# A change to a kernel

A Trainium2 kernel in raw Bass. Each change is traced through the code before it is run; then its result is given, and at the end why.

## The inputs

From the reference program:

~~~python
D_MODEL = 2048
BATCH = 1
SEQ = 512
DEPTH = 2
GRID_W = 64
HEAD_DIM = 128
A_HEADS = 8
A_KV_HEADS = 2
B_HEADS = 4
B_Q_LORA = 512
B_KV_LORA = 256
B_NOPE = 128
B_ROPE = 64
B_V = 128
C_HEADS = 4
WIN_ROWS = 8
WIN_COLS = 16
D_MIX = A_HEADS * HEAD_DIM + B_HEADS * B_V + C_HEADS * HEAD_DIM
Q_BLOCK = 128
ROPE_THETA = 10000.0
NORM_EPS = 1e-6
IN_SPLITS = (
    A_HEADS * HEAD_DIM,
    A_KV_HEADS * HEAD_DIM,
    A_KV_HEADS * HEAD_DIM,
    A_HEADS * HEAD_DIM,
    B_Q_LORA,
    B_KV_LORA,
    B_ROPE,
    B_HEADS * B_V,
    C_HEADS * HEAD_DIM,
    C_HEADS * HEAD_DIM,
    C_HEADS * HEAD_DIM,
    C_HEADS * HEAD_DIM,
)
D_IN = sum(IN_SPLITS)
D_MIX_2 = D_MODEL
EPS = 1e-6
SWA_HEAD_DIM = 64
SWA_HEADS = D_MIX_2 // 2 // SWA_HEAD_DIM
SWA_KV_HEADS = 4
SWA_GROUP = SWA_HEADS // SWA_KV_HEADS
SWA_WIDTH = SWA_HEADS * SWA_HEAD_DIM
SWA_KV_WIDTH = SWA_KV_HEADS * SWA_HEAD_DIM
WINDOW = 128
ROT_DIM = SWA_HEAD_DIM // 4
ROPE_THETA_2 = 500000.0
SG_GROUPS = 8
def setup_inputs(seed=0):
    out = dict(first_inputs(seed))
    for name, value in second_inputs(seed + 1).items():
        if name != "x":
            out[name + "_2"] = value
    return out
def setup_inputs(seed=0):
    import zlib
    import numpy as np
    out = dict(_drawn_inputs(seed))
    spreads = {}
    factors = {'b_mod_2': 4.894,
     'g_post_2': 4.7,
     'swa_sinks_2': 37.338,
     'sg_b_2': 4.845,
     'sg_ln_g_2': 8.0,
     'sg_ln_b_2': 47.18,
     'gla_b_gate_2': 6.691,
     'gla_norm_g_2': 5.774}
    for name, (base, spread) in spreads.items():
        noise = np.random.default_rng([zlib.crc32(name.encode()), seed]).standard_normal(out[name].shape)
        drawn = base * np.exp(spread * noise) if base else spread * noise
        out[name] = __import__('jax').numpy.asarray(drawn.astype(out[name].dtype))
    for name, factor in factors.items():
        out[name] = (out[name] * factor).astype(out[name].dtype)
    return out
~~~

## The kernel

This version passes the check below. Parts that the changes do not touch are left out, as marked.

~~~python
from contextlib import ExitStack
import numpy as np
import concourse.bass as bass
from concourse import mybir
F32 = mybir.dt.float32
F32R = mybir.dt.float32r
I32 = mybir.dt.int32
ALU = mybir.AluOpType
ACT = mybir.ActivationFunctionType
AX = mybir.AxisListType
P = 128
SEQ = 512
TT = SEQ // P
DM = 2048
KC = DM // P
PW = 512
ND = KC // 2
RS, RH = 4, 3
NOUT = DM // PW
NIN, NIN2 = 12, 11
NINS = NIN, NIN2
NP, NP2 = NIN + NOUT, NIN2 + NOUT
NPS = NP, NP2
NSET, NSET2 = NP + 4, NP2 + 4
OSQ, RES, XSQ = 16, 32, 36
EPS = 1e-6
HD = 128
A_H, A_KV, B_H, C_H = 8, 2, 4, 4
B_Q, B_KV, B_NOPE, B_ROPE, B_V = 512, 256, 128, 64, 128
GRID_W = 64
DIN1 = 5952
A_Q0, A_KV0, A_G0, B_CQ0, B_CKV0, B_G0, C_Q0 = 0, 1024, 1536, 2560, 3072, 3392, 3904
B_CKV_W = B_KV + B_ROPE
LEAD = 2
SC_A, SC_B, SC_C = HD ** -0.5, (B_NOPE + B_ROPE) ** -0.5, HD ** -0.5
Y_B, Y_C = 1024, 1536
UNITS = 64
RPB_R, RPB_C = 15, 31
RPB_P = 2 * GRID_W - 1
GM = 14
MASKED = -1e30
S_H, S_KV, S_D, ROT = 16, 4, 64, 16
S_SC = S_D ** -0.5
# ... lines 44 to 58 stand in the diff
UNIT_AT = {}
for first, steps in ((U_B, unit_steps(51, 16)), (U_C, unit_steps(83, 16))):
    UNIT_AT.update({s: first + i for i, s in enumerate(steps)})
for h in range(A_H):
    steps = unit_steps(AQ_JOBS[h] + 1, 4, True)
    UNIT_AT.update({s: U_A + 4 * h + i for i, s in enumerate(steps)})
    AQ_JOBS.append(steps[-1] + (1 if steps[-1] % KC < KC - 2 else 3))
J_CQ, J_QPE, J_QN, J_CKV, J_KN, J_VB, J_QPT, J_AK, J_AQ = 1, 5, 9, 13, 16, 20, 24, 28, 30
JOB_AT = {}
for first, steps in ((J_CQ, (32, 32, 33, 33)), (J_QPE, (34, 34, 35, 35)), (J_QN, (36, 37, 38, 39)),
                     (J_CKV, (39, 39, 40)), (J_KN, (41, 41, 42, 42)), (J_VB, (43, 43, 44, 44)),
                     (J_QPT, (45, 45, 46, 46)), (J_AK, (117, 118)), (J_AQ, AQ_JOBS[0:A_H])):
    for i, s in enumerate(steps):
        JOB_AT.setdefault(s, []).append(first + i)
CQ_AT, QROPE_AT, CKV_AT = 18, 37, 33
G_LOAD_AT, G_MASK_AT = 74, {79: 0, 80: 1, 85: 2, 89: 3}
A_LOAD_AT, AK_AT, AQ_AT = 105, 107, (115, 131)
def branch(u):
    if u < U_C:
        return "B", u // TT, u % TT
    if u < U_A:
        return "C", (u - U_C) // TT, u % TT
    return "A", (u - U_A) // TT, u % TT
DUOS, QUADS = 2 * S_H, S_H // 2
K_AT = 2
QUAD_AT = {4 + 5 * g: g for g in range(QUADS)}
DUO_AT = {5 + 5 * (d // 4) + d % 4: d for d in range(DUOS)}
TURN_LAG, PV_LAG = 2, 4
GELU_AT = {(18 if n < TT else 22) + 3 * n: n for n in range(2 * TT)}
STATS_AT = {36 + 3 * t: t for t in range(TT)}
AGGR_AT, LN_AT = 46, 51
LOGIT_AT, SGT_AT, SGM_AT, CUM_AT = 51, 53, 56, 57
# ... lines 91 to 102 left out
    def __init__(self, sem, per, credit=0):
        self.sem, self.per, self.credit = sem, per, credit
        self.made = 0
    def at(self, blk, l, n):
        return l * self.per[blk] + (self.credit + n + (2 * self.per[0] if blk else 0))
# ... lines 108 to 156 left out
def build(nc, io, only_first=False):
    with ExitStack() as ctx:
# ... lines 159 to 222 left out
        def view(first, *shape, of=zone):
            size = int(np.prod(shape))
            names = "abcd"[:len(shape)]
            v = of[:, first:first + size]
# ... lines 227 to 261 left out
        lin_done = count("lin_done", NP * TT, NP2 * TT, credit=1)
        lin_free = [count(f"lin_free{t}", NP, NP2, credit=1) for t in range(TT)]
# ... lines 264 to 279 left out
        x_new = count("x_new", TT, credit=TT)
# ... lines 281 to 320 left out
        mod_landed = [count(f"mod_landed{s}", 16 * NIN * KC // 2, 0) for s in range(2)]
        mod_used = count("mod_used", NIN * KC, 0, credit=2)
        mod_added = count("mod_added", NIN * KC, 0)
        mod_sum = count("mod_sum", NIN, 0, credit=2)
        mod_ev = count("mod_ev", NIN, 0, credit=1)
        mod_row = count("mod_row", 16 * NIN, 0, credit=1)
# ... lines 327 to 464 left out
        def _(sp):
# ... lines 466 to 473 left out
            def in_set(blk, l, w, col, width=PW, first=0):
                for j in range(first, ND):
                    double(blk, l, w, j, ("w_in", "w_in_2")[blk], col, width)
            def out_set(blk, l, w, p, first=0, last=ND):
                for j in range(first, last):
# ... lines 479 to 481 left out
            def rows_in(first, src):
                n = src.shape[-1] // P
                sp.dma_start(rows[first:first + n, :], src.rearrange("o (k p) -> (o k) p", p=P)).then_inc(small_in.sem, 16)
# ... lines 485 to 521 left out
            for l in range(2):
# ... lines 523 to 527 left out
                in_set(0, l, 0, B_CQ0, first=4 if l == 0 else 0)
                in_set(0, l, 1, B_CKV0, B_CKV_W)
                for t in range(TT):
                    sp.wait_ge(lin_free[t].sem, lin_free[t].at(0, l, 0))
# ... lines 532 to 549 left out
                out_set(0, l, NIN + 2, NIN, 0, LEAD)
# ... lines 551 to 553 left out
                out_set(0, l, NIN + 2, NIN, LEAD)
# ... lines 555 to 592 left out
        def _(pe):
            ALL = tuple((t, t) for t in range(TT))
            def weights(blk, l, w, use, banks=ALL, width=PW, n0=None, ahead=None, at={}, side=None, turned=False):
                for j in range(ND):
                    pe.wait_ge(lo_done.sem, lo_done.at(blk, l, w * ND + j + 1))
                    c = cell(blk, l, w, j) % RH
                    for a in range(2):
                        k = 2 * j + a
                        hi_w, lo_w = whi[:, c, a, 0:width], wlo[:, c, a, 0:width]
                        if n0 is not None:
                            pe.wait_ge(xp_free.sem, xp_free.at(blk, l, n0 + k + 1))
                        if ahead is not None and k + 4 < KC:
                            ahead(k + 4)
                        for b, t in banks:
                            if k == 0:
                                pe.wait_ge(lin_free[b].sem, lin_free[b].at(blk, l, use))
                            out = LIN[b][:, 0:width]
                            if turned:
                                hi_x, lo_x = act_hi[:, k, :], act_lo[:, k, :]
                                pe.matmul(out, lo_w[:, tok(t)], hi_x, start=(k == 0), stop=False)
                                pe.matmul(out, hi_w[:, tok(t)], hi_x, start=False, stop=False)
                                mm = pe.matmul(out, hi_w[:, tok(t)], lo_x, start=False, stop=(k == KC - 1))
                            else:
                                hi_x, lo_x = act_hi[:, k, tok(t)], act_lo[:, k, tok(t)]
                                pe.matmul(out, hi_x, lo_w, start=(k == 0), stop=False)
                                pe.matmul(out, hi_x, hi_w, start=False, stop=False)
                                mm = pe.matmul(out, lo_x, hi_w, start=False, stop=(k == KC - 1))
                            if k == KC - 1:
                                mm.then_inc(lin_done.sem, 1)
                            if a == 1 and (b, t) == banks[-1] and j < ND - 1:
                                mm.then_inc(w_used.sem, 1)
                        if k in at:
                            at[k]()
                        if side is not None:
                            side(l, use * KC + k)
# ... lines 628 to 636 left out
                    pe.wait_ge(gated.sem, gated.at(blk, l, k + TT))
                pe.wait_ge(xp_free.sem, xp_free.at(blk, l, 2 * KC + k + 1 - 4))
                r = (k + KC // 2) % KC if blk == 0 else k
                for t in range(TT):
                    tr = pe.transpose(XP[k % 4][:, tok(t)], Y[:, t, tok(r)], ident[:, :])
                tr.then_inc(xp_done.sem, 1)
            def four(turns, k):
                def go():
                    for i in range(4):
                        turns(k + i)
                return go
            def x_ahead(blk, l, h):
                def turns(k):
                    turns_x(blk, l, h, k)
                return {6 + k // 2: four(turns, k) for k in range(0, KC, 4)}
            HALF_BANKS = [[((2 * i, 2 * h), (2 * i + 1, 2 * h + 1)) for i in range(2)] for h in range(2)]
            def layer_start(blk, l, widths, side=None):
                if (blk, l) == (0, 0):
                    for k in range(4):
                        turns_x(0, 0, 0, k)
                    weights(0, 0, 0, 0, HALF_BANKS[0][0], n0=0, ahead=lambda k: turns_x(0, 0, 0, k))
                    pe.wait_ge(boot_dve, 1)
                else:
                    weights(blk, l, 0, 0, HALF_BANKS[0][0], n0=0)
                weights(blk, l, 1, 0, HALF_BANKS[0][1], widths[1], at=x_ahead(blk, l, 1))
                weights(blk, l, 2, 1, HALF_BANKS[1][0], n0=KC)
                weights(blk, l, 3, 1, HALF_BANKS[1][1], widths[1], side=side)
            def layer_end(blk, l):
                n, to = NPS[blk], after(blk, l)
                for i in range(2):
                    weights(blk, l, n + i, n - 2, HALF_BANKS[0][i])
# ... lines 668 to 678 stand in the diff
            def job0(blk, l, n, at=6):
                pe.wait_ge(job_ev.sem, job_ev.at(blk, l, 0))
                pe.wait_ge(small_in.sem, small_in.at(blk, l, 16 * (3, 6)[blk]))
                apart(pe)
                pe.transpose(bank[at][:, 0:n], rows[0:n, :], ident[0:n, 0:n]).then_inc(job_done.sem, 1)
            def job(l, n):
                kind, parts, width, dst, scale = job_of(n)
                if n == J_CQ:
                    pe.wait_ge(prep.sem, prep.at(0, l, CQ_READY + 1))
                if n == J_QPE:
                    pe.wait_ge(b_in.sem, b_in.at(0, l, 48))
                    pe.wait_ge(job_ev.sem, job_ev.at(0, l, J_QPE))
                if n == J_QPT:
                    pe.wait_ge(prep.sem, prep.at(0, l, QPE_READY + 1))
                if n == J_CKV:
                    pe.wait_ge(prep.sem, prep.at(0, l, CKV_READY + 1))
                if n == J_KN:
                    pe.wait_ge(job_ev.sem, job_ev.at(0, l, J_KN))
                if n == J_AK:
                    pe.wait_ge(prep.sem, prep.at(0, l, AK_READY + 1))
                    pe.wait_ge(exp_done.sem, exp_done.at(0, l, U_A))
                if n == J_AQ:
                    pe.wait_ge(job_ev.sem, job_ev.at(0, l, J_AQ))
                if n in (J_AQ, J_AQ + 4):
                    pe.wait_ge(prep.sem, prep.at(0, l, AQ_READY + 1 + (n - J_AQ) // 4))
                if n > J_AQ:
                    pe.wait_ge(exp_done.sem, exp_done.at(0, l, U_A + 4 * (n - J_AQ) - 1))
                if J_CQ + 2 <= n < J_AK:
                    pe.wait_ge(job_ev.sem, job_ev.at(0, l, n - 1))
                apart(pe)
                if kind == "turn":
# ... lines 710 to 712 left out
                    for r, (lhs, rhs) in enumerate(parts):
                        mm = pe.matmul(job_bank(n)[:, 0:width], lhs, rhs, start=(r == 0), stop=(r == len(parts) - 1))
                mm.then_inc(job_done.sem, 1)
            def score(l, u):
                br, h, t = branch(u)
                if u == U_B:
                    pe.wait_ge(job_ev.sem, job_ev.at(0, l, J_AK))
                if br == "A" and t == 0:
                    pe.wait_ge(job_ev.sem, job_ev.at(0, l, J_AQ + h + 1))
                if u >= 2:
                    pe.wait_ge(exp_done.sem, exp_done.at(0, l, u - 1))
                parts = score_parts(br, h, t)
                for r, (lhs, rhs) in enumerate(parts):
                    mm = pe.matmul(bank[4 + u % 2][:, :], lhs, rhs, start=(r == 0), stop=(r == len(parts) - 1))
                mm.then_inc(score_done.sem, 1)
            def turn(l, u):
                pe.wait_ge(exp_done.sem, exp_done.at(0, l, u + 1))
                if u >= 1:
                    pe.wait_ge(pt_done.sem, pt_done.at(0, l, u))
                for kt in range(TT):
                    mm = pe.transpose(bank[6][:, tok(kt)], probs[:, u % 2, tok(kt)], ident[:, :])
                mm.then_inc(turn_done.sem, 1)
            def pv(l, u, sums):
                br, h, t = branch(u)
                pe.wait_ge(pt_done.sem, pt_done.at(0, l, u + 1))
                if u >= 1:
                    pe.wait_ge(fin_done.sem, fin_done.at(0, l, u))
                pe.wait_ge(mod_ev.sem, mod_ev.at(0, l, sums))
                for kt in range(TT):
                    mm = pe.matmul(bank[7][:, 0:HD], probsT[:, u % 2, tok(kt)], values(br, h, kt),
                                   start=(kt == 0), stop=(kt == TT - 1))
# ... lines 744 to 754 stand in the diff
                    job(l, n)
                if s in UNIT_AT:
                    score(l, UNIT_AT[s])
            def mod_row_sum(l, p):
                pe.wait_ge(mod_added.sem, mod_added.at(0, l, (p + 1) * KC))
                pe.wait_ge(mod_ev.sem, mod_ev.at(0, l, p))
                for i in range(PW // P):
                    mm = pe.matmul(MSUM[:, i:i + 1], macc[:, p % 2, tok(i)], ones[:, 0:1], start=True, stop=True)
                mm.then_inc(mod_sum.sem, 1)
            pe.sem_inc(w_used.sem, w_used.credit)
            pe.sem_inc(mod_sum.sem, mod_sum.credit)
            pe.sem_inc(lin_done.sem, lin_done.credit)
            pe.sem_inc(turn_done.sem, turn_done.credit)
            pe.sem_inc(pv_done.sem, pv_done.credit)
            pe.wait_ge(boot_pool, 7)
            pe.wait_ge(boot_dma, 16)
            job0(0, 0, 2 * KC + 6, at=3)
            for l in range(2):
                layer_start(0, l, (PW, B_CKV_W), side1)
                for p in range(2, NIN):
                    at = {}
# ... lines 776 to 788 stand in the diff
                    pe.wait_ge(prep.sem, prep.at(1, l, S_READY + 1))
                    pe.wait_ge(job_ev.sem, job_ev.at(1, l, J_CG + 1))
                    apart(pe)
                for t in range(TT):
                    mm = pe.transpose(bank[4 + c][:, tok(t)], kv_s[:, t, tok(c)], ident[:, :])
                mm.then_inc(job_done.sem, 1)
            def swa_queries(l, g):
                if g == 0:
                    pe.wait_ge(job_ev.sem, job_ev.at(1, l, J_K + 1))
                else:
                    pe.wait_ge(exp_done.sem, exp_done.at(1, l, 4 * g))
                for t in range(TT):
                    mm = pe.transpose(bank[4][:, tok(t)], q_s[:, t, tok(g)], ident[:, :])
                mm.then_inc(job_done.sem, 1)
            def swa_scores(l, d):
                g = d // 4
                if d % 4 == 0:
                    pe.wait_ge(job_ev.sem, job_ev.at(1, l, J_Q + g + 1))
                if d >= 2:
                    pe.wait_ge(exp_done.sem, exp_done.at(1, l, d))
                for i in range(2):
                    for e in range(2):
                        n, ks, cols_ = units_of(d + e)[i]
                        half = slice(e * S_D, (e + 1) * S_D)
                        mm = pe.matmul(bank[4 + e][:, cols_], qT_s[half, g % 2, tok(n)],
                                       kT_s[half, g // 4, ks[0] * P:(ks[-1] + 1) * P], start=True, stop=True)
                mm.then_inc(score_done.sem, 1)
            def swa_turn(l, d):
                pe.wait_ge(exp_done.sem, exp_done.at(1, l, d + 1))
                if d >= 1:
                    pe.wait_ge(pt_done.sem, pt_done.at(1, l, d))
                for kt in range(duo_width(d) // P):
# ... lines 821 to 889 left out
            def chunk_state(l, c):
                t, half = c // 2, slice(c % 2 * CHUNK, (c % 2 + 1) * CHUNK)
                if c == 0:
                    pe.wait_ge(ge_done.sem, ge_done.at(1, l, 2))
                    for i in range(TT):
                        pe.wait_ge(lin_free[i].sem, lin_free[i].at(1, l, 7))
# ... lines 896 to 993 left out
            for l in range(2):
                layer_start(1, l, (PW, PW))
                weights(1, l, 4, 2)
# ... lines 997 to 1000 left out
                for p in range(SIDE0, NIN2):
                    at = {}
                    if p == NIN2 - 1:
                        def y_ahead():
# ... lines 1005 to 1007 left out
                        at[14] = y_ahead
                    weights(1, l, p + 2, p, side=side, at=at)
                weights(1, l, NIN2 + 2, NIN2, n0=2 * KC, ahead=lambda k: turns_y(1, l, k))
                weights(1, l, NIN2 + 3, NIN2 + 1)
                layer_end(1, l)
        @block.scalar
        def _(act):
# ... lines 1015 to 1080 left out
            def take_copy(dst, width=PW, blk=0, tiles=(0, 2)):
                def go(l, p):
                    for t in tiles:
                        act.wait_ge(lin_done.sem, lin_done.at(blk, l, p * TT + t + 1))
                        act.activation(dst(t, p), LIN[t][:, 0:width], ACT.Copy).then_inc(lin_free[t].sem, 1)
# ... lines 1086 to 1101 left out
            def take_turned(dst, scale):
                def go(l, p):
                    for t in range(TT):
                        act.wait_ge(lin_done.sem, lin_done.at(0, l, p * TT + t + 1))
                        act.activation(dst[:, t, :], LIN[t][:, :], ACT.Copy, scale=scale).then_inc(lin_free[t].sem, 1)
                return go
            def take_latents(l, h, i):
                for b in ((0,), (2, 3))[i]:
# ... lines 1110 to 1112 left out
                    act.activation(dst, LIN[b][:, 0:dst.shape[-1]], ACT.Copy).then_inc(lin_free[b].sem, 1)
            def take_heads(l, h, i):
                act.wait_ge(lin_done.sem, lin_done.at(1, l, h * TT + 2 * i + 1))
                act.activation(heads_of(q_s[:, 2 * h, i * PW:(i + 1) * PW]), heads_from(LIN[2 * i]), ACT.Copy)\
                   .then_inc(lin_free[2 * i].sem, 1)
            def mod_row_out(l, p):
                act.wait_ge(mod_sum.sem, mod_sum.at(0, l, p + 1))
                act.wait_ge(mod_row.sem, mod_row.at(0, l, 16 * p))
                act.activation(mrow[:, :], MSUM[:, 0:PW // P], ACT.Copy).then_inc(mod_ev.sem, 1)
                act.wait_ge(mod_ev.sem, mod_ev.at(0, l, p + 1))
                act.dma_start(mod_dram[bass.ds(l, 1), bass.ds(p * PW, PW)].rearrange("o (i c) -> c (o i)", c=P), mrow[:, :],
                              allow_slow_non_contiguous=True).then_inc(mod_row.sem, 16)
            def x_save(blk, l, t):
                act.wait_ge(x_new.sem, x_new.at(blk, l, t + 1 - TT))
# ... lines 1127 to 1133 left out
            def normalise(blk, l, h, c):
                act.wait_ge(xrs_done.sem, xrs_done.at(blk, l, h + 1))
                part = slice(c * DM // 2, (c + 1) * DM // 2)
                for t in (2 * h, 2 * h + 1):
                    act.activation(xs(blk, t)[:, part], Y[:, t, part], ACT.Copy, scale=rs[:, XSQ + t:XSQ + t + 1])\
                       .then_inc(x_norm.sem, 1)
            def turned_x(blk, l, h):
                def go(k):
                    act.wait_ge(xp_done.sem, xp_done.at(blk, l, KC * h + k + 1))
                    x = XP[k % 4][:, 0:SEQ // 2]
                    if blk == 0:
                        act.activation(act_hi[:, k, half(h)], x, ACT.Copy, scale=cols[:, k:k + 1]).then_inc(xp_hi.sem, 1)
                        return
                    act.wait_ge(xp_free.sem, xp_free.at(1, l, KC * h + k + 1 - 2))
                    mod = dict(scale=cols[:, k:k + 1], bias=cols[:, KC + k:KC + k + 1])
                    act.activation(turn_tmp[:, k % 2, half(h)], x, ACT.Identity, **mod)
                    act.activation(act_hi[:, k, half(h)], x, ACT.Identity, **mod).then_inc(xp_hi.sem, 1)
                return go
            def turned_y(blk, l):
                def go(k):
                    act.wait_ge(xp_done.sem, xp_done.at(blk, l, 2 * KC + k + 1))
                    act.activation(act_hi[:, k, :], XP[k % 4][:, :], ACT.Copy, scale=0.5).then_inc(xp_hi.sem, 1)
                return go
            def resolve(blk, l):
                def between(j):
                    if j in (5, 7):
                        x_square(blk, l, 2 + (j - 5) // 2)
                return dict(between=between, turned=turned_x(0, 0, 0) if (blk, l) == (0, 0) else None)
            def settle(blk, l):
                def between(j):
                    if j in (5, 7) and after(blk, l):
# ... lines 1165 to 1172 stand in the diff
                def between(j):
                    if j in (2, 3):
                        normalise(blk, l, h, j - 2)
                    if j == 5 and h == 0:
                        act.wait_ge(job_ev.sem, job_ev.at(blk, l, 1))
                    if j >= 5:
                        four(go, 4 * (j - 5))
                return dict(between=between, ahead=lambda: four(go, 12))
            def begin(blk, l, w):
                def between(j):
                    if j == 3:
                        cg_high(l)
                    sines(l)(j)
                return dict(between=between) if blk == 1 and w == 3 else {}
            def exp(l, u):
                br, h, t = branch(u)
                act.wait_ge(max_done.sem, max_done.at(0, l, u + 1))
                if u >= 2:
                    act.wait_ge(turn_done.sem, turn_done.at(0, l, u - 1))
                kw = dict(bias=nmx[:, u % 4, 1:2])
                if br == "A":
                    kw["scale"] = rsq[:, t, h:h + 1]
                elif br == "C":
                    kw["scale"] = -1.0
                act.activation(probs[:, u % 2, :], bank[4 + u % 2][:, :], ACT.Exp, accum_out=sm[:, u % 4:u % 4 + 1], **kw)\
                   .then_inc(exp_done.sem, 1)
            def take_turn(l, u):
                act.wait_ge(turn_done.sem, turn_done.at(0, l, u + 1))
                if u >= 2:
                    act.wait_ge(pv_done.sem, pv_done.at(0, l, u - 1))
                act.activation(probsT[:, u % 2, :], bank[6][:, :], ACT.Copy).then_inc(pt_done.sem, 1)
            def load_bias(l):
                act.wait_ge(g_built.sem, g_built.at(0, l, 16 * 2 * C_H))
                act.wait_ge(fin_done.sem, fin_done.at(0, l, U_C))
                apart(act)
                act.dma_start(gmask[:, :], io["near_mask"]).then_inc(g_in.sem, 16)
                for i, at in enumerate((ZT, ZV)):
                    act.dma_start(view(at, 2 * GM * GRID_W),
                                  g_dram[bass.ds(l, 1), :, 2 * i:2 * i + 2].rearrange("o p h m k -> (o p) (h m k)"))\
                       .then_inc(g_in.sem, 16)
            def load_tables(l):
                act.wait_ge(fin_done.sem, fin_done.at(0, l, U_A))
                apart(act)
                act.dma_start(view(ZT, 2 * TT * HD), io["rope_a"].rearrange("p a t d -> p (a t d)")).then_inc(a_in.sem, 16)
                for n, name in enumerate(("a_q_norm", "a_k_norm")):
                    src = io[name][bass.ds(l, 1), :]
                    act.dma_start(gains_a[:, n, :], src.broadcast_to([P, HD])).then_inc(a_in.sem, 16)
            def query_squares(l, half):
                if half == 0:
                    act.wait_ge(prep.sem, prep.at(0, l, AK_READY + 1))
                else:
                    act.wait_ge(prep.sem, prep.at(0, l, AQ_READY + 1))
                for t in range(TT):
                    act.wait_ge(lin_free[t].sem, lin_free[t].at(0, l, 7 + half))
# ... lines 1227 to 1234 stand in the diff
                    exp(l, UNIT_AT[s])
                if s == G_LOAD_AT:
                    load_bias(l)
                if s == A_LOAD_AT:
                    load_tables(l)
                if s in AQ_AT:
                    query_squares(l, AQ_AT.index(s))
            def take_out_tile(blk, l, p, t, b):
                n, q = out_index(blk, p, t), p - NINS[blk]
                if osq_done.at(blk, l, n - 1) > 0:
                    act.wait_ge(osq_done.sem, osq_done.at(blk, l, n - 1))
                act.wait_ge(lin_done.sem, lin_done.at(blk, l, NINS[blk] * TT + n + 1))
                spare = gate_tmp1[t % 2] if blk == 0 else (mprod, junk)[t % 2][:, :]
                c = OSQ + t * NOUT + q
                act.activation(spare, LIN[b][:, :], ACT.Square, accum_out=ss[:, c:c + 1]).then_inc(osq_done.sem, 1)
            def take_out_half(blk, l, h, i):
                for b in (2 * i, 2 * i + 1):
                    take_out_tile(blk, l, NPS[blk] - 2 + i, 2 * h + b % 2, b)
            def take_out_all(blk):
                def go(l, p):
                    for t in range(TT):
                        take_out_tile(blk, l, p, t, t)
                return go
            act.sem_inc(exp_done.sem, exp_done.credit)
            act.sem_inc(mod_ev.sem, mod_ev.credit)
            act.sem_inc(ajob_ev.sem, ajob_ev.credit)
            act.sem_inc(mod_row.sem, mod_row.credit)
            act.sem_inc(pt_done.sem, pt_done.credit)
            def sines(l):
                def go(j):
                    if j == 5:
# ... lines 1266 to 1290 left out
            def gelu_square(l, n):
                if n % TT == 0:
                    for t in range(TT):
                        act.wait_ge(lin_free[t].sem, lin_free[t].at(1, l, SIDE0 + n // TT + 1))
# ... lines 1295 to 1341 left out
                    k = DECAY_AT[s]
                    act.wait_ge(ge_done.sem, ge_done.at(1, l, k + 1))
                    take_decays(l, 5 + k, k % 2)
                g = LEVEL.index(s) if s in LEVEL else -1
                if 0 <= g < 4 * (LEVELS + 1):
                    act.wait_ge(gt_done.sem, gt_done.at(1, l, g + 1))
                    if g >= 2:
                        act.wait_ge(gs_done.sem, gs_done.at(1, l, g - 1))
                    act.activation(qkT[:, g % 2, :, :].rearrange("p w n -> p (w n)"), TURNB[:, :], ACT.Copy)\
                       .then_inc(gte_done.sem, 1)
            act.wait_ge(job_done.sem, job_done.at(0, 0, 1))
            act.wait_ge(job_ev.sem, job_ev.at(0, 0, 1))
            act.activation(ctmp[:, :], bank[3][:, KC + 6:2 * KC + 6], ACT.Tanh, scale=0.5).then_inc(boot_act, 1)
            for t in range(2):
                x_square(0, 0, t)
            for c in range(2):
                normalise(0, 0, 0, c)
            for j in range(LEAD):
                split_hi(0, 0, 0, j)
            act.wait_ge(job_ev.sem, job_ev.at(0, 0, 1))
            four(turned_x(0, 0, 0), 0)
            for l in range(2):
                layer_start(0, l, take_latents, side1)
                panel(0, l, 2, take_turned(qT_c, -SC_C), side=side1)
                panel(0, l, 3, take_turned(kT_c, 1.0), side=side1)
                panel(0, l, 4, take_copy(lambda t, p: v_c[:, t, :], tiles=range(TT)), side=side1)
                panel(0, l, 5, take_copy(lambda t, p: kv_a[:, t, :], tiles=range(TT)), side=side1)
                act.wait_ge(x_saved.sem, x_saved.at(0, l, 16 * TT))
                for p in range(6, 8):
                    panel(0, l, p, take_copy(lambda t, p: Y[:, t, (p - 6) * PW:(p - 5) * PW], tiles=range(TT)), side=side1)
                turned = turned_y(0, l)
                for p in range(8, NIN):
# ... lines 1374 to 1380 stand in the diff
                layer_start(1, l, take_heads)
                panel(1, l, 2, take_copy(lambda t, p: kv_s[:, t, :], blk=1))
                act.wait_ge(sink_in.sem, sink_in.at(1, l, 16))
                act.wait_ge(x_saved.sem, x_saved.at(1, l, 16 * TT))
                panel(1, l, 3, take_copy(lambda t, p: u_g(t), blk=1, tiles=range(TT)), side=side)
                panel(1, l, 4, take_copy(lambda t, p: v_g[:, t, :], blk=1, tiles=range(TT)), side=side)
                panel(1, l, 5, take_copy(lambda t, p: qk_g[:, t, :, :].rearrange("p w n -> p (w n)"), blk=1, tiles=range(TT)), side=side)
                panel(1, l, 6, take_copy(lambda t, p: vv_g[:, t, :], blk=1, tiles=range(TT)), side=side)
                turned = turned_y(1, l)
                for p in range(7, NIN2):
                    panel(1, l, p, take_tanh(1), side=side, ahead=(lambda: four(turned, 0)) if p == NIN2 - 1 else None)
                panel(1, l, NIN2, take_out_all(1), turned=turned)
                panel(1, l, NIN2 + 1, take_out_all(1))
                layer_end(1, l)
            for t in (2, 3):
                x_save(1, 2, t)
        @block.vector
        def _(dve):
            def split_lo(blk, l, w, j, width=PW):
                c = cell(blk, l, w, j)
                dve.wait_ge(hi_done.sem, hi_done.at(blk, l, w * ND + j + 1))
                used, n = ring_free(blk, w, j)
                dve.wait_ge(used.sem, used.at(blk, l, n))
                dve.tensor_tensor(wlo[:, c % RH, :, 0:width], stage[:, c % RS, :, 0:width],
                                  whi[:, c % RH, :, 0:width].bitcast(F32), ALU.subtract).then_inc(lo_done.sem, 1)
            def run(blk, l, w, width=PW, then=None, between=None, turned=None, ahead=None, take=None, side=None, s0=0):
                for j in range(LEAD, ND):
                    split_lo(blk, l, w, j, width)
                    if turned:
                        turned(2 * j)
                        turned(2 * j + 1)
                    if between:
# ... lines 1413 to 1464 left out
            def take_copy(dst, width=PW, blk=0):
                def go(l, p):
                    for t in (1, 3):
                        dve.wait_ge(lin_done.sem, lin_done.at(blk, l, p * TT + t + 1))
                        dve.tensor_copy(dst(t, p), LIN[t][:, 0:width]).then_inc(lin_free[t].sem, 1)
                return go
            def take_latents(l, h, i):
                if i == 0:
                    dve.wait_ge(lin_done.sem, lin_done.at(0, l, h * TT + 2))
                    dve.tensor_copy(cq_b[:, 2 * h + 1, :], LIN[1][:, :]).then_inc(lin_free[1].sem, 1)
            def take_heads(l, h, i):
                dve.wait_ge(lin_done.sem, lin_done.at(1, l, h * TT + 2 * i + 2))
                dve.tensor_copy(heads_of(q_s[:, 2 * h + 1, i * PW:(i + 1) * PW]), heads_from(LIN[2 * i + 1]))\
                   .then_inc(lin_free[2 * i + 1].sem, 1)
            def take_gate(blk):
                def go(l, p):
# ... lines 1481 to 1483 left out
                    def gate(t):
                        dve.wait_ge(tanh_done.sem, tanh_done.at(blk, l, (p - GATE0[blk]) * TT + t + 1))
                        dve.scalar_tensor_tensor(out=tmp(t), in0=tmp(t), scalar=1.0, in1=LIN[t][:, :], op0=ALU.add, op1=ALU.mult)\
                           .then_inc(lin_free[t].sem, 1)
                    def apply(t):
                        y = Y[:, t, col:col + PW]
                        dve.wait_ge(lin_free[t].sem, lin_free[t].at(blk, l, p + 1))
# ... lines 1491 to 1550 left out
            def residual(blk, l, t):
                to = (after(blk, l) or (1, 1))[0]
                dve.wait_ge(end_in.sem, end_in.at(blk, l, 16 * (t + 1)))
                for b in range(TT):
                    dve.wait_ge(lin_free[b].sem, lin_free[b].at(blk, l, NPS[blk] - 1 + t // 2))
                dve.scalar_tensor_tensor(out=Y[:, t, :], in0=Y[:, t, :], scalar=rs[:, RES + t:RES + t + 1], in1=xs(to, t),
                                         op0=ALU.mult, op1=ALU.add).then_inc(x_new.sem, 1)
# ... lines 1558 to 1656 left out
            def take_out_tile(blk, l, p, t, b):
                n, q = out_index(blk, p, t), p - NINS[blk]
                dve.wait_ge(osq_done.sem, osq_done.at(blk, l, n + 1))
                dve.tensor_tensor(Y[:, t, q * PW:(q + 1) * PW], LIN[b][:, :],
                                  view(gain_at[blk] + q * PW, PW), ALU.mult).then_inc(lin_free[b].sem, 1)
# ... lines 1662 to 1679 left out
            def latent_squares(l, x, width, h):
                first = 2 if width == B_KV else 0
                for b in (first, first + 1):
                    dve.wait_ge(lin_free[b].sem, lin_free[b].at(0, l, h + 1))
# ... lines 1684 to 1717 left out
            def key_sums(l):
                for t in range(TT):
                    dve.wait_ge(lin_free[t].sem, lin_free[t].at(0, l, 6))
# ... lines 1721 to 1768 left out
            def side1(l, s):
                if s - UNIT_PV in UNIT_AT:
                    finish(l, UNIT_AT[s - UNIT_PV])
                for n in JOB_AT.get(s, ()):
                    take_job(l, n)
                if s in UNIT_AT:
                    row_max(l, UNIT_AT[s])
# ... lines 1776 to 1810 left out
            for c in lin_free:
                dve.sem_inc(c.sem, c.credit)
            for c in (xp_free, job_ev, fin_done, x_new):
# ... lines 1814 to 1858 left out
            def rope_queries(l):
                for t in range(TT):
                    dve.wait_ge(lin_free[t].sem, lin_free[t].at(1, l, 2))
                dve.wait_ge(rot_done.sem, rot_done.at(1, l, 2))
                swa_rope(l, q_s, S_H, PP).then_inc(dve_link.next(), 1)
            def rope_keys(l):
                for t in range(TT):
                    dve.wait_ge(lin_free[t].sem, lin_free[t].at(1, l, SIDE0))
# ... lines 1867 to 1945 left out
            def soft_start(l):
# ... lines 1947 to 1949 left out
                for t in range(TT):
                    dve.wait_ge(lin_free[t].sem, lin_free[t].at(1, l, 6))
# ... lines 1952 to 2126 left out
            for l in range(2):
# ... lines 2128 to 2131 left out
                for p in range(8, NIN):
                    panel(0, l, p, take_gate(0), side=side1, ahead=(lambda: four(turned, 0)) if p == NIN - 1 else None)
# ... lines 2134 to 2136 left out
                panel(0, l, NIN, take_out_all(0), between=gain_landed, turned=turned)
                panel(0, l, NIN + 1, take_out_all(0))
# ... lines 2139 to 2164 left out
        def _(pool):
# ... lines 2166 to 2172 left out
            pool.dma_start(rpb_pad[0:2 * C_H * RPB_R, 48:48 + RPB_C],
                           io["c_rpb"].rearrange("l h r c -> (l h r) c")).then_inc(boot_rpb, 16)
            pool.wait_ge(boot_dve, 2)
            def mod_load(l, p, k):
                pool.wait_ge(mod_used.sem, mod_used.at(0, l, p * KC + k + 1 - 2))
                src = io["w_mod_2"][bass.ds(l, 1), k * P:(k + 1) * P, bass.ds(p * PW, PW)]
                pool.dma_start(wmod[:, k % 2, :], src.rearrange("o p n -> (o p) n")).then_inc(mod_landed[k % 2].sem, 16)
            def mod_panel(l, p, ring):
                mod_load(l, p, 0)
                for k in range(KC):
                    m = p * KC + k
                    if k + 1 < KC:
                        mod_load(l, p, k + 1)
                    pool.wait_ge(mod_landed[k % 2].sem, mod_landed[k % 2].at(0, l, 16 * (p * (KC // 2) + k // 2 + 1)))
                    if k == 0:
                        pool.wait_ge(mod_sum.sem, mod_sum.at(0, l, p - 1))
                    apart(pool)
                    pool.tensor_scalar(mprod[:, :], wmod[:, k % 2, :], csil[:, k:k + 1], 0.0, ALU.mult, ALU.add)\
                        .then_inc(mod_used.sem, 1)
                    pool.wait_ge(mod_used.sem, mod_used.at(0, l, m + 1))
                    apart(pool)
                    if k == 0:
                        pool.tensor_copy(macc[:, ring, :], mprod[:, :]).then_inc(mod_added.sem, 1)
                    else:
                        pool.tensor_tensor(macc[:, ring, :], macc[:, ring, :], mprod[:, :], ALU.add).then_inc(mod_added.sem, 1)
                    pool.wait_ge(mod_added.sem, mod_added.at(0, l, m + 1))
            def bias_tiles(l):
                for h in range(C_H):
                    for rr in range(2):
                        src = bass.AP(tensor=rpb_dram.tensor,
                                      offset=((l * C_H + h) * RPB_R + 1 - rr) * RPB_P + GRID_W - 1,
                                      ap=[[RPB_P, GM], [-1, GRID_W], [1, GRID_W]])
# ... lines 2205 to 2211 stand in the diff
                    pool.wait_ge(boot_rpb, 16)
                    pool.dma_start(rpb_dram, rpb_pad[0:2 * C_H * RPB_R, :]).then_inc(boot_rpb, 16)
                    pool.wait_ge(boot_rpb, 32)
                bias_tiles(l)
                mod_panel(l, 1, 1)
                with pool.Fori(1, NIN // 2) as half:
                    for ring in range(2):
                        mod_panel(l, 2 * half + ring, ring)
            with pool.Fori(0, 2) as l:
                one = bass.ds(l, 1)
                pool.wait_ge(fin_done.sem, fin_done.at(1, l, DUOS))
                apart(pool)
                pool.wait_ge(gelu_dve.sem, gelu_dve.at(1, l, 4 * TT))
                apart(pool)
                def spread(dst, src, landed):
                    pool.dma_start(dst, src.broadcast_to([P, src.shape[-1]])).then_inc(landed.sem, 16)
                for i in range(2):
                    pool.dma_start(gate_w[i * G_RANK:(i + 1) * G_RANK, :], io["gla_w_gate_up_2"][one].rearrange("o r n -> (o r) n"))\
                        .then_inc(gate_in.sem, 16)
                spread(gate_b, io["gla_b_gate_2"][one, :], gate_in)
                pool.dma_start(sg_wt, io["sg_w_2"][one].rearrange("o g t s -> t (o g) s")).then_inc(sg_in.sem, 16)
                spread(ln_g, io["sg_ln_g_2"][one, :], sg_in)
                spread(ln_b, io["sg_ln_b_2"][one, :], sg_in)
                pool.dma_start(gmasks, io["gla_masks"]).then_inc(sg_in.sem, 16)
                pool.dma_start(gsum, io["gla_sums"]).then_inc(gla_in.sem, 16)
                spread(gla_g[:, :], io["gla_norm_g_2"][one, :], gla_in)
                for g in range(4 * (LEVELS + 1)):
                    pr, level, i = g // (2 * LEVELS + 2), g // 2 % (LEVELS + 1), g % 2
                    if level == 0:
                        continue
                    n = pr * 12 + (level - 1) * 2 + i
# ... lines 2243 to 2266 left out
~~~

## The check

Each version is built for the chip and then run in the instruction-level simulator with its race detector on. The run must end, and the outputs must be finite and agree with the reference within bounds. A version can fail by a data race, a semaphore race, a deadlock, NaN or inf, wrong values, a read of memory that it has not written, or a refusal by the build. The simulator fills memory that was never written with NaN and refuses most reads of bytes that still belong to an earlier tile.

## Change 1, to the kernel above

~~~diff
--- before.py
+++ after.py
@@ -44,15 +44,15 @@
 SG_G, SG_C = 8, 64
 G_H, G_DK, G_DV, G_RANK, CHUNK = 4, 64, 128, 16, 64
 LEVELS = 6
-MOD_AT = {2: 0, 3: 1, 4: 2, 5: 3, 6: 4, 7: 5, 8: 6, 9: 7, 10: 8, 11: 9, 13: 10, 14: 11}
 CUM, TAIL = LEVELS, LEVELS + 1
 SIDE0, CG0, Z0 = 3, 3584, 3600
 GATE0 = 8, 7
 U_B, U_C, U_A = 0, 16, 32
-UNIT_TURN, UNIT_PV, ROW_SUM = 2, 4, 4
+UNIT_TURN, UNIT_PV = 2, 4
+SUM_AT = {44: 0, 58: 1, 70: 2, 82: 3, 97: 4, 109: 5, 121: 6, 134: 7, 147: 8, 160: 9, 173: 10, 186: 11}
 GATED_STEPS = (2, 3, 4, 5, 6, 7, 8, 9, 10, 12, 14)
 def unit_steps(first, n, gates=False):
-    free = [s for s in range(first, first + 3 * n) if (s + UNIT_PV) % KC not in (ROW_SUM, ROW_SUM + 1)
+    free = [s for s in range(first, first + 3 * n) if s + UNIT_PV not in SUM_AT and s + UNIT_PV - 1 not in SUM_AT
             and (s < GATE0[0] * KC or not gates or s % KC in GATED_STEPS)]
     return free[:n]
 AQ_JOBS = [124]
@@ -668,11 +668,7 @@
                 at = {}
                 if to:
                     at[2] = lambda: job0(*to, (KC + 6, 88)[to[0]])
-                if blk == 0:
-                    at[4] = lambda: mod_row_sum(l, MOD_AT[NP - 2])
                 weights(blk, l, n + 2, n - 1, HALF_BANKS[1][0], at=at)
-                if blk == 0:
-                    pe.wait_ge(mod_ev.sem, mod_ev.at(0, l, NIN))
                 if to:
                     pe.wait_ge(job_ev.sem, job_ev.at(*to, 1))
                 weights(blk, l, n + 3, n - 1, HALF_BANKS[1][1], at=x_ahead(*to, 0) if to else {})
@@ -744,11 +740,11 @@
                 mm.then_inc(pv_done.sem, 1)
             def side1(l, s):
                 p, k = s // KC, s % KC
-                if k == ROW_SUM and p in MOD_AT:
+                if s in SUM_AT:
                     pe.wait_ge(fin_done.sem, fin_done.at(0, l, sum(a + UNIT_PV < s for a in UNIT_AT)))
-                    mod_row_sum(l, MOD_AT[p])
+                    mod_row_sum(l, SUM_AT[s])
                 if s - UNIT_PV in UNIT_AT:
-                    pv(l, UNIT_AT[s - UNIT_PV], sum(p_ * KC + ROW_SUM <= s for p_ in MOD_AT))
+                    pv(l, UNIT_AT[s - UNIT_PV], sum(a <= s for a in SUM_AT))
                 if s - UNIT_TURN in UNIT_AT:
                     turn(l, UNIT_AT[s - UNIT_TURN])
                 for n in JOB_AT.get(s, ()):
@@ -776,13 +772,13 @@
                     if p == NIN - 1:
                         def y_ahead():
                             pe.wait_ge(fin_done.sem, fin_done.at(0, l, UNITS))
-                            pe.wait_ge(mod_ev.sem, mod_ev.at(0, l, 10))
+                            pe.wait_ge(mod_ev.sem, mod_ev.at(0, l, NIN))
                             for k in range(4):
                                 turns_y(0, l, k)
-                        at[12] = y_ahead
+                        at[13] = y_ahead
                     weights(0, l, p + 2, p, side=side1, turned=p in (2, 3), at=at)
                 weights(0, l, NIN + 2, NIN, n0=2 * KC, ahead=lambda k: turns_y(0, l, k))
-                weights(0, l, NIN + 3, NIN + 1, at={4: lambda: mod_row_sum(l, MOD_AT[NIN + 1])})
+                weights(0, l, NIN + 3, NIN + 1)
                 layer_end(0, l)
             def swa_keys(l, c):
                 if c == 0:
@@ -1165,8 +1161,6 @@
                         x_square(*after(blk, l), (j - 5) // 2)
                     elif j in (5, 7):
                         x_save(1, 2, (j - 5) // 2)
-                    if j == 6 and blk == 0:
-                        mod_row_out(l, MOD_AT[NP - 2])
                 return dict(between=between)
             def turn_half(blk, l, h):
                 go = turned_x(blk, l, h)
@@ -1227,8 +1221,8 @@
                     act.activation(tmp_a[:, t, :], Y[:, t, half * PW:(half + 1) * PW], ACT.Square).then_inc(aq_sq.sem, 1)
             def side1(l, s):
                 p, k = s // KC, s % KC
-                if k == ROW_SUM and p in MOD_AT:
-                    mod_row_out(l, MOD_AT[p])
+                if s in SUM_AT:
+                    mod_row_out(l, SUM_AT[s])
                 if s - UNIT_TURN in UNIT_AT:
                     take_turn(l, UNIT_AT[s - UNIT_TURN])
                 if s in UNIT_AT:
@@ -1374,7 +1368,6 @@
                     panel(0, l, p, take_tanh(0), side=side1, ahead=(lambda: four(turned, 0)) if p == NIN - 1 else None)
                 panel(0, l, NIN, take_out_all(0), turned=turned)
                 panel(0, l, NIN + 1, take_out_all(0))
-                mod_row_out(l, MOD_AT[NIN + 1])
                 layer_end(0, l)
             act.wait_ge(mod_row.sem, mod_row.at(0, 2, 0))
             for l in range(2):
@@ -2205,7 +2198,7 @@
                         pool.dma_start(g_dram[l, rr * GRID_W:(rr + 1) * GRID_W, h].rearrange("c m k -> m c k"), src)\
                             .then_inc(g_built.sem, 16)
             for l in range(2):
-                pool.wait_ge(x_new.sem, x_new.at(0, l, -2))
+                pool.wait_ge(lin_free[3].sem, lin_free[3].at(0, l, 1))
                 apart(pool)
                 mod_panel(l, 0, 0)
                 if l == 0:
~~~

### Trace

1. The hunks, in order.
 - Constants: `MOD_AT` and `ROW_SUM` go. `SUM_AT` gives the twelve row sums absolute steps 44 to 186. `unit_steps` now excludes steps relative to `SUM_AT`, so `UNIT_AT`, `AQ_JOBS` and `JOB_AT` move.
 - PE `layer_end`: a row sum (MSUM, `macc`) and the `mod_ev` NIN wait go.
 - PE `side1`: the sum is keyed by `s`; `pv`'s `sums` argument is recounted.
 - PE last gate panel: `y_ahead` waits for `mod_ev` NIN instead of 10 and moves from `at[12]` to `at[13]`. The `at` on NIN+3 goes.
 - Scalar `settle`: a `mod_row_out` goes.
 - Scalar `side1`: keyed by `SUM_AT`.
 - Scalar main loop: one `mod_row_out` goes.
 - Pool: the wait on `x_new` becomes one on `lin_free[3]`, ahead of `mod_panel` (`wmod`, `mprod`, `macc`).

2. Names. `ROW_SUM` and `MOD_AT` are removed. Their printed users in PE `layer_end`, PE `side1`, the NIN+3 call, scalar `settle`, scalar `side1` and the scalar loop are all edited. Of the schedule constants, the printed vector `side1` uses only `UNIT_AT`, `JOB_AT` and `UNIT_PV`. Whether a left-out line still uses them is not visible. `SUM_AT` is defined before `unit_steps` is called. No stale name is found.

3. Does every sum have a PE step? `side` gets `use * KC + k`. `layer_start` runs it with use 1 (steps 16 to 31), and the panels p = 2..11 run steps 32 to 191. First, 44 is p = 2, k = 12; middle, 109 is p = 6, k = 13; last, 186 is p = 11, k = 10. The values 0 to 11 each occur once in increasing order, so `mod_sum` rises in panel order. The removed sums for panels 10 and 11 are replaced by 173 and 186. Closed.

4. MSUM shares a bank with `pv`, as `pe.wait_ge(mod_ev.sem, mod_ev.at(0, l, sums))` suggests. At s = 58, `mod_row_sum(l, 1)` first waits for `fin_done` of the units with a + 4 < 58: 51, 52 and 53, so 3. It also waits for `mod_ev.at(0, l, 1)`, the evacuation of sum 0. Later `pv` calls count `sum(a <= s for a in SUM_AT)`, here 2, so they wait for that sum's `mod_ev`. The orders on both sides of MSUM are kept.

5. Scalar side. `mod_row_out(l, SUM_AT[s])` waits for `mod_sum.at(0, l, p + 1)`, and its `mod_row` wait is 16·p above the layer base. For p = 11 that asks for 176 beyond the credit, the eleven earlier DMAs. After sum 11, `mod_ev` reaches NIN. The wait removed from `layer_end` is covered if `y_ahead` really passes its own NIN wait; that is followed in step 8.

6. Pool wait. `lin_free[3].at(0, l, 1)` is 2 for l = 0 and 18 for l = 1 (per layer 16, credit 1). LIN[3] use 0 is filled by `weights(blk, l, 1, 0, HALF_BANKS[0][1], ...)`, banks ((2,0),(3,1)), and freed by scalar `take_latents` with i = 1. Could l = 1 start before the old condition of two `x_new` increments? Half 0 of layer 1 multiplies the normalised tiles 0 and 1, which come from those residuals, so the new wait comes later. Could the delay close a cycle at l = 0? The first consumer, the sum at step 44, comes after use 0 in PE order, and LIN[3] use 0 needs no printed mod product. Closed. The `macc` ring: l = 1, p = 0 asks `mod_sum.at(0, 1, -1)` = 12 + 2 - 1 = 13, so eleven sums of layer 0, the last of them panel 10 in ring 0. Closed.

7. New unit steps. Excluded s are sum - 4 and sum - 3: 40, 41, 54, 55, 66, 67, 78, 79, 93, 94, 105, 106, 117, 118, 130, 131, 143, 144, 156, 157, 169, 170, 182, 183.
 - B from 51: 51–53, 56–65, 68–70, sixteen units.
 - C from 83: 83–92, 95–100, sixteen units.
 - A, four per head, with s % 16 in `GATED_STEPS` from step 128 on:
 h0 from 125: 125, 126, 127, 132; next job 133.
 h1 from 134: 134, 135, 136, 137; job 138.
 h2 from 139: 139 is k = 11, refused; 140, 142, then 143 and 144 excluded, 145 is k = 1; 146, 147; job 148.
 h3 from 149: 149–152; job 153.
 h4 from 154: 154; 155 refused; 156, 157 excluded; 158; 159–161 refused; 162, 163; job 164.
 h5 from 165: 165–168; job 169.
 h6 from 170: 170 excluded, 171 refused; 172, 174; 175–177 refused; 178, 179; job 180.
 h7 from 181: 181; 182, 183 excluded; 184, 185, 186.
 Every call finds its four within `3 * n` steps. Unit 63, the last, has step 186.

8. Does `y_ahead` still come after the last unit? Unit 63 is scored at 186, turned at 188 (`s - UNIT_TURN in UNIT_AT`) and its `pv` is issued at 190 (`s - UNIT_PV in UNIT_AT`), which is p = 11, k = 14. `y_ahead` sits in `at[13]` of the p = 11 panel: step 11·16 + 13 = 189. The lines in `weights` are `if k in at: at[k]()` followed by `side(l, use * KC + k)`. So at step 189 PE stops in `pe.wait_ge(fin_done.sem, fin_done.at(0, l, UNITS))`, with `pv(l, 63, ...)` still ahead in its own program.

9. Can `fin_done` reach 64 without that `pv`? Vector calls `finish(l, UNIT_AT[s - UNIT_PV])` once per unit. `pv` itself treats `fin_done.at(0, l, u)` as units 0..u-1 finished, so 64 means unit 63 finished. The body of `finish` is left out. It has to consume the bank 7 product of `pv`, signalled by `pv_done`, so its increment for unit 63 follows PE's step 190. Credits do not help, since `at` adds the credit into the threshold. Unit 62, step 185, also has its `pv` at 189, and `side` at 189 runs after `at[13]`, so two units are missing.

10. Was there slack before? The old exclusion was s % 16 in (0, 1). Old A heads: h0 125, 126, 127, 130; h1 132–135; h2 137, 138, 140, 142, job 145; h3 146–149; h4 151–154; h5 156, 158, 162, 163; h6 165–168; h7 170, 172, 174, 178. The last `pv` was at 182, before `at[12]` at 188, which agrees with the passing version. The new exclusions push the last unit eight steps later, while `y_ahead` moves only one.

11. Remaining: the `mod_ev` NIN wait in `y_ahead` would be satisfiable, as sum 11 is issued at 186 and its `fin_done` wait counts units with a + 4 < 186, that is up to 181 (61 units, last `pv` at 185). `query_squares` half 1 at step 131 precedes head 4's job at 153. Neither blocks earlier.

12. Weighing. The sums, the MSUM ordering and the Pool wait hold. The wait at step 189 depends on PE work placed at 189 and 190 behind it, on every schedule and already in layer 0. PE stops; vector waits for the last products, and the remaining engines follow. The forecast is a deadlock.

Verdict before the run: it deadlocks (chance of passing: 3 in 100).

### Result

The version deadlocked.

~~~text
DeadlockException: Deadlock detected!
simulate(): machine quiescent with 11 timeline(s) still parked — deadlock:
  Core 0: DVE waits for PE, PE waits for DVE.
  The program has branches, so an instruction said to be still to come may never run.
  Core 0: DVE is stuck at I-26998 (Reciprocal, kernel.py:1645): pv_done (Sem132) is 66 and must be >= 67. PE I-6022 (Matmult, kernel.py:738) would add 1, but comes 22 instructions after I-5995, where PE is stuck; 129 more instructions would add to it.
  Core 0: PE is stuck at I-5995 (EventSemaphore, just before kernel.py:641): fin_done (Sem133) is 64 and must be >= 66. DVE I-27000 (TensorScalarPtr, kernel.py:1648) would add 1, but comes 1 instruction after I-26998, where DVE is stuck; 129 more instructions would add to it.
  Core 0: ACT is stuck at I-21660 (Activation, kernel.py:1151): xp_done (Sem122) is 32 and must be >= 33. PE I-6000 (Matmult, kernel.py:641) would add 1, but comes 5 instructions after I-5995, where PE is stuck; 159 more instructions would add
~~~

## Trying a fix

Steps 8 and 9 found it: PE's `fin_done` wait, 64 against 66, is `y_ahead` in `at[13]`; DVE's `pv_done` wait, 66 against 67, needs the `pv` behind it. The last `pv` is at 190, so `at[15]`, step 191, is the first place after it.

~~~diff
--- before.py
+++ after.py
@@ -776,5 +776,5 @@
                             for k in range(4):
                                 turns_y(0, l, k)
-                        at[13] = y_ahead
+                        at[15] = y_ahead
                     weights(0, l, p + 2, p, side=side1, turned=p in (2, 3), at=at)
                 weights(0, l, NIN + 2, NIN, n0=2 * KC, ahead=lambda k: turns_y(0, l, k))
~~~

`at[15]` runs before `side` of step 191 but after `side` of 190, so both missing `pv` calls are issued before the wait for `UNITS`; `mod_ev` NIN follows the sum at 186. No count changes, and the four turns still precede the NIN + 2 weights. The risk is in the left-out bodies of scalar and vector `run`: their `ahead` must follow the side steps of the last unit, which likely holds. Chance of passing: 85 in 100.

The patched version passed the check.

The run confirms that the program ends with correct values once `y_ahead` follows the `pv` of step 190; it was not run on a chip. The risk the forecast placed in the left-out `ahead` code was a guess, and the pass shows it did no harm here. This cures the fault: the new sums, unit steps and Pool wait all stay. It gives up two steps of lead for the four early turns.

## Why change 1 failed

The rule is in the code: PE meets its waits in program order, and `weights` runs `at[k]()` before `side(l, use * KC + k)`. A wait in PE's `at[k]` can therefore count on none of PE's own `side` work of step k or later, nor on work of another engine that needs it.

Before the change, the older exclusions ended the `pv` calls six steps ahead of `y_ahead`.

A chip would hang as well: the code itself makes PE wait for work it issues later, the unsatisfiable dependencies that the Trainium skill's page on debugging hangs lists as a cause.

The trace in hindsight. The forecast of a deadlock was right. Steps 8 and 9 decided it and hold: the first compared the two places in PE's program, the second counted two units missing, which the result bears out.

Step 9 rested on the left-out body of `finish`; the DVE Reciprocal parked on `pv_done` settles that doubt. Step 2's doubt about stale names is settled too, since the program was built and the patched version ran to its end. The passes given in steps 4 to 6 for the sums and the Pool wait fit the patched version, which leaves those lines alone and passes.

To carry over. When a change moves steps of a hand-made schedule and also a wait for the last of them, list the steps to the end and compare the last producer's step with the wait's. At equal steps, check which of the two the loop body runs first.
